# A change to a kernel

A Trainium2 kernel in raw Bass. Each change is traced through the code before it is run; then its result is given, and at the end why.

## The inputs

From the reference program:

~~~python
D_MODEL = 1024
BATCH = 1
SEQ = 512
DEPTH = 2
GRID_W = 64
CTX_LEN = 256
N_EVEN = (DEPTH + 1) // 2
N_ODD = DEPTH // 2
EPS = 1e-6
NA_HEADS = 8
NA_DH = 64
NA_W = NA_HEADS * NA_DH
NA_WIN_R = 8
NA_WIN_C = 16
DN_HEADS = 4
DN_DK = 128
DN_DV = 128
DN_QK_W = DN_HEADS * DN_DK
DN_W = DN_HEADS * DN_DV
DN_CONV_W = 2 * DN_QK_W + DN_W
DN_CONV = 5
DN_CHUNK = 64
MIX0_W = NA_W + DN_W
OFF_DN = 3 * NA_W
OFF_AB = OFF_DN + DN_CONV_W
OFF_Z = OFF_AB + 4 * DN_HEADS
IN0_W = OFF_Z + MIX0_W
HY_W = D_MODEL
HY_ORDER = 2
HY_DIRS = 2
HY_CONV = 3
HY_EMB = 33
HY_BANDS = (HY_EMB - 1) // 2
HY_FFN = 64
HY_TARGET = 1e-2
HY_DECAY_MIN = math.log(HY_TARGET) / 1.5
HY_DECAY_MAX = math.log(HY_TARGET) / 0.3
IN1_W = (HY_ORDER + 1) * HY_W + HY_W
N_MIXERS = 2
NORM_EPS = 1e-6
N_HEADS = 16
N_KV_HEADS = 4
HEAD_DIM = D_MODEL // N_HEADS
KV_GROUP = N_HEADS // N_KV_HEADS
Q_BLOCK = 128
ROPE_THETA = 10000.0
ROPE_PAIRS = HEAD_DIM // 4
RWKV_HEAD = 64
RWKV_HEADS = D_MODEL // RWKV_HEAD
def setup_inputs(seed=0):
    out = dict(first_inputs(seed))
    for name, value in second_inputs(seed + 1).items():
        if name != "x":
            out[name + "_2"] = value
    return out
def setup_inputs(seed=0):
    import zlib
    import numpy as np
    out = dict(_drawn_inputs(seed))
    spreads = {}
    factors = {'rwkv_k_k_2': 4.462, 'rwkv_ln_g_2': 4.603, 'rwkv_ln_b_2': 4.345}
    for name, (base, spread) in spreads.items():
        noise = np.random.default_rng([zlib.crc32(name.encode()), seed]).standard_normal(out[name].shape)
        drawn = base * np.exp(spread * noise) if base else spread * noise
        out[name] = jnp.asarray(drawn.astype(out[name].dtype))
    for name, factor in factors.items():
        out[name] = (out[name] * factor).astype(out[name].dtype)
    return out
~~~

## The kernel

This version passes the check below. Parts that the changes do not touch are left out, as marked.

~~~python
import math
from contextlib import ExitStack
import numpy as np
import concourse.bass as bass
from concourse import mybir
F32 = mybir.dt.float32
ALU = mybir.AluOpType
ACT = mybir.ActivationFunctionType
AX = mybir.AxisListType
ADD, SUB, MUL, MAX, MIN = ALU.add, ALU.subtract, ALU.mult, ALU.max, ALU.min
D = 1024
KT = 8
NX = 512
NC = 256
NT = NX + NC
RNG = ((0, NX), (NX, NC))
SLOT = 2048
# ... lines 18 to 20 left out
MEM = 49100
class Sig:
    def __init__(self, sem, owner):
        self.sem, self.owner, self.n, self.count = sem, owner, 0, {}
    def up(self, *key, by=1):
        self.n += by
        self.count[key] = self.n
        if self.owner is not None:
            self.owner.last = (self.sem, self.n)
        return self.sem, by
    def at(self, *key):
        return self.sem, self.count.get(key, 0)
class Quiet:
    def then_inc(self, *_):
        return self
    def wait_ge(self, *_):
        return self
# ... lines 38 to 43 left out
    def tensor_tensor(self, *_, **k):
        return self
    def tensor_scalar(self, *_, **k):
        return self
# ... lines 48 to 61 left out
    def dma_start(self, *_, **k):
        return self
# ... lines 64 to 66 left out
    def wait_ge(self, sem, value):
        assert value > 0 or isinstance(self.h, Quiet), (self.name, sem)
        if self.seen.get(id(sem), 0) < value:
            self.h.wait_ge(sem, value)
            self.seen[id(sem)] = value
class Core:
    def __init__(self, nc, es, ins):
        self.nc, self.es, self.ins = nc, es, ins
        self.mem = es.enter_context(nc.sbuf_tensor("mem", [128, MEM], F32))
# ... lines 76 to 82 left out
        self.pe, self.dve, self.act, self.pool, self.sp = (Eng(h, n) for h, n in zip(hs, ("pe", "dve", "act", "pool", "sp")))
        self.eng = {e.name: e for e in (self.pe, self.dve, self.act, self.pool, self.sp)}
        self.real, self.top = real, 0
# ... lines 86 to 89 left out
        self.ring = Ring(self, "slab", self.slots)
    def alloc(self, n):
        a = self.mem[:, self.top:self.top + n]
        self.top += n
        assert self.top <= MEM, self.top
        return a
    def a3(self, x, y):
        return self.alloc(x * y).rearrange("p (a b) -> p a b", b=y)
    def sig(self, name, owner=None):
        s = self.sigs.get(name)
        if s is None:
            s = self.sigs[name] = Sig(self.es.enter_context(self.nc.semaphore(name)), None)
        s.owner = self.eng[owner] if owner else None
        return s
# ... lines 104 to 118 left out
        at, out = MEM - sum(sizes), []
# ... lines 120 to 123 left out
class Ring:
    def __init__(self, K, name, slots, tag=0):
        self.tag = tag
        self.K, self.name, self.slots, self.fetched, self.taken, self.spent_at = K, name, slots, 0, 0, {}
# ... lines 128 to 136 left out
    def fetch(self, view, src):
        n, sp, m = self.fetched, self.K.sp, len(self.slots)
        self.fetched += 1
        for sig, key in self.spent_at.get(n - m, ()):
            sp.wait_ge(*sig.at(*key))
        sp.h.dma_start(view(self.slots[self.slot(n)]), src).then_inc(*self.landed(n).up(self.tag, n, by=16))
# ... lines 143 to 156 left out
        ins = e.h.matmul(out, l, r, start=(i == 0), stop=(i == n - 1))
    return ins
def weave(*streams):
    live = list(streams)
    while live:
        for g in list(live):
            try:
                next(g)
# ... lines 165 to 167 left out
def run(*streams):
    for _ in weave(*streams):
        pass
def bc(ap, n):
    return ap.unsqueeze(2).broadcast_to([128, ap.shape[1], n])
def bm(ap, n):
    return ap.unsqueeze(1).broadcast_to([128, n, ap.shape[1]])
# ... lines 175 to 182 left out
for _n, _c in (("c", 16), ("e_norm_g", 8), ("e_mod_b", 24), ("conv", 60), ("dn_g", 1), ("a_log", 8), ("dt_b", 8),
               ("o_norm_g", 8), ("o_mod_b", 24), ("hconv", 72), ("skip", 16), ("fin_g", 8), ("b1", 1), ("f1", 1),
               ("b2", 1), ("f2", 1),
               ("c2", 16), ("mod_b0", 48), ("mod_b1", 48), ("n1g0", 8), ("n1g1", 8), ("n2g0", 8), ("n2g1", 8), ("qg", 1), ("kg", 1),
               ("mix", 48), ("a0", 16), ("w0", 16), ("k_k", 8), ("k_a", 8), ("r_k", 8), ("ln_g", 8), ("ln_b", 8), ("final_g", 8)):
    _pv(_n, _c)
# ... lines 189 to 198 stand in the diff
        b = 1 << l
        t, s = i[:, None] // b, i[None, :] // b
        m = (t % 2 == 1) & (s == t - 1)
        ms.append(m.T if d else m)
    return ms
def const_pack():
    i = np.arange(128)
    c = np.zeros((128, _cnn), np.float32)
    def put(n, a):
        o, w = CN[n]
        c[:, o:o + w] = a
    put("ident", np.eye(128))
    put("ones", 1.0)
    bo = (i[:, None] // 64 == i[None, :] // 64).astype(np.float64)
    put("bones", bo)
    put("cent", np.eye(128) - bo / 64)
# ... lines 215 to 219 left out
    put("rope", P)
    put("mc0", i[:, None] <= i[None, :])
    put("mc1", i[:, None] >= i[None, :])
    for d in range(2):
        put(f"cm{d}", np.concatenate([m[:, 0:64] | m[:, 64:128] for m in level_masks(d)[:6]], axis=1))
    put("sel", i[:, None] % 32 == np.arange(2)[None, :])
    put("eps", np.array([1e-6, 128e-6, 64e-6, 64e-5, 1.0, 0.0, 0.0, 0.0])[None, :])
# ... lines 227 to 229 left out
def C(K, n, j=None, w=128):
    o, n_ = CN[n]
    return K.cn[:, o:o + n_] if j is None else K.cn[:, o + j * w:o + (j + 1) * w]
def PVC(K, n, j=0, w=1):
    o, _ = PV[n]
    return K.pvt[:, o + j:o + j + w]
EPS6, EPS128, EPS64, EPSGN, ONE = range(5)
def E_(K, i):
    o, _ = CN["eps"]
    return K.cn[:, o + i:o + i + 1]
def vacant(K, b):
    for sig, key in K.busy.get(b, ()):
        K.pe.wait_ge(*sig.at(*key))
def slabs(cols, mslab=2):
    nm = cols[1] // 128
    return [(cols[0] + m * 128, m, min(mslab, nm - m)) for m in range(0, nm, mslab)]
def linear_pe(K, tag, cols, act, ranges, banks, ev, beside=None, across=0):
    pe, lin, i = K.pe, K.sig("lin", "pe"), 0
    if across:
        (r0, rn), = ranges
        held = [K.take(kn(256)) for _ in range(across)]
        for j in range(2 * across):
            vacant(K, banks[j])
        for k in range(KT):
            x = act(k, r0, rn)
            for j in range(2 * across):
                ins = pe.h.matmul(K.ps[banks[j]][:, 0:rn], held[j // 2][1][:, k, j % 2 * 128:j % 2 * 128 + 128], x, start=k == 0, stop=k == KT - 1)
                if k == KT - 1:
                    ins.then_inc(*lin.up(tag, j))
# ... lines 259 to 264 stand in the diff
        for j in range(w):
            for (r0, rn) in ranges:
                b = banks[i % len(banks)]
                vacant(K, b)
                group(pe, K.ps[b][:, 0:rn], ((s[:, k, j * 128:(j + 1) * 128], act(k, r0, rn)) for k in range(KT)), KT).then_inc(*lin.up(tag, i))
                K.busy[b] = [(ev, (tag, i))]
                i += 1
                if beside:
                    next(beside, None)
        K.spent(n, lin, tag, i - 1)
def linear_sp(K, w, cols, beside=None, tiles=2, skip=0):
    for c, m, n in slabs(cols)[skip:]:
        K.fetch(kn(n * 128), wsrc(w, c, n * 128))
        for _ in range(tiles if beside else 0):
            next(beside, None)
# ... lines 280 to 282 left out
        for ri, (r0, rn) in enumerate(ranges):
# ... lines 284 to 286 left out
ALL = tuple(range(8))
def setup(K):
    K.busy = {}
    K.cn = K.alloc(_cnn)
    K.pvt = K.alloc(_pvn)
    K.xall = K.alloc(KT * NT)
    K.xt = K.xall[:, 0:KT * NX].rearrange("p (k n) -> p k n", n=NX)
    K.xc = K.xall[:, KT * NX:KT * NT].rearrange("p (k n) -> p k n", n=NC)
    rows = K.alloc(1024)
    K.rows, K.rowmem = [rows[:, 0:512], rows[:, 512:1024]], rows[:, 0:512]
    K.csmem, K.spare = K.alloc(512), K.alloc(1)
# ... lines 298 to 309 stand in the diff
            K.act.h.activation(K.cs[n][:, :, 0:2], PVC(K, n, 0, 16).rearrange("p (a b) -> p a b", b=2), ACT.Silu).then_inc(*gate.up(n))
    sp()
    for n in ("c", "c2"):
        K.dve.h.memset(K.cs[n], 0.0).then_inc(*zero.up(n))
    for e in (K.pe, K.dve, K.act, K.pool):
        e.wait_ge(*ld.at("pv"))
    act()
MODS = {"e_mod_b": ("e_mod_w", 24, "c"), "o_mod_b": ("o_mod_w", 24, "c"), "mod_b0": ("mod_w_2", 48, "c2"), "mod_b1": ("mod_w_2", 48, "c2")}
def mod_jobs(*parts):
    return [(n, m) for n, lo, hi in parts for m in range(lo, hi, 4)]
def mod_stream(K, banks, bq, jobs, ring=None):
    ring = ring or K.ring
# ... lines 322 to 326 left out
    row, out, gate = K.sig("mod_row", "dve"), K.sig("mod_out", "dve"), K.sig("gate", "act")
    kn4 = lambda b: b[:, 0:2048].rearrange("p (k n) -> p k n", n=512)
    bank = lambda i: banks[i % len(banks)]
    def pe():
        for i, q in plan:
            if i is not None:
# ... lines 333 to 336 left out
                for h in range(2):
                    c, s = ring.take(kn4)
# ... lines 339 to 352 left out
    def dve():
        for i, q in plan:
            if i is not None:
                n, m = jobs[i]
                K.dve.wait_ge(*mm.at(n, m, 1))
                if i >= 2:
                    K.dve.wait_ge(*turn.at(*jobs[i - 2]))
                K.dve.h.tensor_copy(K.rows[i % 2], K.ps[bank(i)]).then_inc(*row.up(n, m))
            if q is not None:
                n, m = jobs[q]
                K.dve.wait_ge(*turn.at(n, m))
                t = K.ps[bq][:, 0:8].rearrange("p (a b) -> p a b", b=2)
                K.dve.h.tensor_tensor(K.mv[n][:, m:m + 4, :], t, PVC(K, n, m, 4).unsqueeze(2).broadcast_to([128, 4, 2]), ADD).then_inc(*out.up(n, m))
            yield
    def sp():
        for i, _ in plan:
            if i is not None:
                n, m = jobs[i]
                w = K.ins[MODS[n][0]]
                w = w if len(w.shape) == 2 else w[int(n[-1])]
                for h in range(2):
                    ring.fetch(kn4, w[h * 512:h * 512 + 512, m * 128:m * 128 + 512].rearrange("(k p) n -> p k n", p=128))
            yield
# ... lines 376 to 380 left out
def scales(K, name, i_sh, i_sc, g, o=None):
    mv, sc = K.mv[name], K.sig("scales", "dve")
    o = K.a3(8, 2) if o is None else o
    for i in (i_sh, i_sc):
        K.dve.wait_ge(*modulated(K, name, i))
    K.dve.h.tensor_scalar(o, mv[:, i_sc * 8:i_sc * 8 + 8, :], 1.0, None, ADD).then_inc(*sc.up(g, 0))
    K.dve.wait_ge(*sc.at(g, 0))
    K.dve.h.tensor_tensor(o, o, PVC(K, g, 0, 8).unsqueeze(2).broadcast_to([128, 8, 2]), MUL).then_inc(*sc.up(g, 1))
    return *scaled(K, name, i_sh, o), (sc, (g, 1))
class Norm:
    def __init__(self, K, tag, src, ranges, ready, sq, acc, rs, banks, gain=None):
        self.K, self.tag, self.src, self.ready, self.sq, self.acc, self.rsb, self.banks = K, tag, src, ready, sq, acc, rs, banks
        self.R, self.gain = list(enumerate(ranges)), gain
        self.sqs, self.rs, self.out = K.sig("nrm_sq", "act"), K.sig("nrm_rs", "act"), K.sig("nrm_out", "act")
        self.sm, self.ml, self.pl = K.sig("nrm_sum", "pe"), K.sig("nrm_mul", "dve"), K.sig("nrm_acc", "pool")
    def sets(self):
        out = [((ri,), r0, rn, self.sq, self.acc, None) for ri, (r0, rn) in self.R]
        if self.gain:
            g, sq, acc, _ = self.gain
# ... lines 400 to 407 left out
    def part(k, sq, acc, r0, rn):
        return (sq[k % 2] if k else acc)[:, r0:r0 + rn]
    def squares(self):
        K, tag, sqs, pl, part = self.K, self.tag, self.sqs, self.pl, self.part
        for k in range(KT):
            for i, (name, r0, rn, sq, acc, g) in enumerate(self.sets()):
                sig, key = self.ready(0 if g else name[0], k)
                K.act.wait_ge(*sig.at(*key))
                if k >= 3:
                    K.act.wait_ge(*pl.at(tag, *name, k - 2))
                K.act.h.activation(part(k, sq, acc, r0, rn), self.src(k, r0, rn), ACT.Square, scale=g(k) if g else 1.0).then_inc(*sqs.up(tag, *name, k))
                if 0 < k < KT - 1:
                    K.pool.wait_ge(*sqs.at(tag, *name, k))
                    if k > 1:
                        K.pool.wait_ge(*pl.at(tag, *name, k - 1))
                    K.pool.h.tensor_tensor(part(0, sq, acc, r0, rn), part(0, sq, acc, r0, rn), part(k, sq, acc, r0, rn), ADD).then_inc(*pl.up(tag, *name, k))
    def sums(self):
        K, tag, sqs, sm, pl, part = self.K, self.tag, self.sqs, self.sm, self.pl, self.part
        K.act.h.activation(K.spare, C(K, "eps")[:, ONE:ONE + 1], ACT.Ln).then_inc(*sqs.up(tag, "table"))
        for last in (False, True):
            for i, (name, r0, rn, sq, acc, g) in enumerate(self.sets()):
                if last:
                    K.pe.wait_ge(*sqs.at(tag, *name, KT - 1))
                    K.pe.h.matmul(self.bank(i), C(K, "ones"), part(KT - 1, sq, acc, r0, rn), start=False, stop=True).then_inc(*sm.up(tag, *name))
# ... lines 432 to 437 left out
        for i, (name, r0, rn, *_) in enumerate(R):
            K.act.wait_ge(*sm.at(tag, *name))
# ... lines 440 to 442 left out
    def root(self, ss, q, *name):
        K, tag = self.K, self.tag
        K.act.h.activation(q, ss, ACT.Ln, bias=E_(K, EPS6), scale=1.0 / D).then_inc(*self.rs.up(tag, *name, 0))
        K.act.wait_ge(*self.rs.at(tag, *name, 0))
        K.act.h.activation(q, q, ACT.Exp, scale=-0.5).then_inc(*self.rs.up(tag, *name, 1))
    def chain(self):
        K, tag, V, ml, q, r = self.K, self.tag, self.K.dve, self.ml, self.gain[3], self.rsb
        V.wait_ge(*self.rs.at(tag, 0, 1))
        V.h.tensor_tensor(q, r, r, MUL).then_inc(*ml.up(tag, "s"))
        V.wait_ge(*self.sm.at(tag, "g"))
        V.wait_ge(*ml.at(tag, "s"))
        V.h.tensor_tensor(q, q, self.bank(len(self.R)), MUL).then_inc(*ml.up(tag, "t"))
        K.act.wait_ge(*ml.at(tag, "t"))
        self.root(q, q, "g")
        V.wait_ge(*self.rs.at(tag, "g", 1))
        V.h.tensor_tensor(q, q, r, MUL).then_inc(*ml.up(tag, "r"))
    def factors(self, e, ri):
        e.wait_ge(*self.rs.at(self.tag, ri, 1))
        r0, rn = self.R[ri][1]
        return self.rsb[:, r0:r0 + rn]
    def apply(self, dst, post, late=()):
        return apply_norm(self.K, self.tag, self.src, dst, [x for _, x in self.R], self.factors, post, late)
def apply_norm(K, tag, src, dst, ranges, factors, post, late, first=0):
    ml, out = K.sig("nrm_mul", "dve"), K.sig("nrm_out", "act")
    for sig, key in late:
        K.act.wait_ge(*sig.at(*key))
    for ri, (r0, rn) in sorted(enumerate(ranges), key=lambda x: x[0] != first):
        q = factors(K.dve, ri)
        for k in range(KT):
            K.dve.h.tensor_tensor(dst(k, r0, rn), src(k, r0, rn), q, MUL).then_inc(*ml.up(tag, ri, k))
            K.act.wait_ge(*ml.at(tag, ri, k))
            post(k, ri, dst(k, r0, rn)).then_inc(*out.up(tag, ri, k))
    def normed(k, r0, rn):
        K.pe.wait_ge(*out.at(tag, 1 if r0 else 0, k))
        return dst(k, r0, rn)
    return normed
def modulate(K, A, B):
    return lambda k, ri, d: K.act.h.activation(d, d, ACT.Identity, bias=B(k, ri), scale=A(k, ri))
def xt_ap(K):
    return lambda k, r0, rn: K.xt[:, k, 0:rn] if r0 == 0 else K.xc[:, k, 0:rn]
def XR(K, m, r0):
    return K.xt[:, m, :] if r0 == 0 else K.xc[:, m, :]
def residual(K, tag, name, gi, cols, ranges, banks, beside=None, ready=None):
    lin, ev = K.sig("lin", "pe"), K.sig("res", "dve")
    K.dve.wait_ge(*modulated(K, name, gi))
    for i, m, ri, r0, rn, p in linear_tiles(K, cols, ranges, banks):
# ... lines 489 to 493 left out
        K.dve.h.scalar_tensor_tensor(out=x, in0=p, scalar=K.mv[name][:, gi * 8 + m, ri:ri + 1], in1=x, op0=MUL, op1=ADD).then_inc(*ev.up(tag, i))
# ... lines 495 to 500 left out
def attention_memory(K):
    m = K.alloc(6144)
    S = [m[:, i * 768:i * 768 + 768] for i in range(4)]
    return {"all": m, "S": [S[0:2], S[2:4]], "pt": [m[:, 3072:4608], m[:, 4608:6144]],
            "st": [[K.alloc(2) for _ in range(2)] for _ in range(4)]}
def attend(K, tag, pairs, R, ready, bias_in=None):
    jobs = [(p, t) for p in range(len(pairs)) for t in range(pairs[p].nqt)]
    n = len(jobs)
    sc, tr, vl = K.sig("at_scores", "pe"), K.sig("at_turn", "pe"), K.sig("at_values", "pe")
# ... lines 510 to 512 left out
    of = lambda i: pairs[jobs[i][0]]
    groups = lambda i: (2 * of(i).nt + 3) // 4
    copier = lambda i, g: pd if g == groups(i) - 1 else pa
    before = [sum(groups(j) for j in range(i)) for i in range(n)]
# ... lines 517 to 530 left out
    def pe():
        for i in range(n + 2):
# ... lines 533 to 535 left out
            if i < n:
# ... lines 537 to 541 left out
                for j in range(len(parts[0])):
                    for o in range(2):
# ... lines 544 to 551 left out
                        if j == len(parts[0]) - 1:
                            ins.then_inc(*sc.up(tag, i, o))
# ... lines 554 to 587 left out
    def dve():
        V = K.dve
        for i in range(n + 2):
            if i < n:
                P, (p, t) = of(i), jobs[i]
                for o in range(2):
                    V.wait_ge(*sc.at(tag, i, o))
# ... lines 595 to 615 left out
        A = K.act
# ... lines 617 to 644 left out
    first = [next(j for j in range(n) if jobs[j][0] == p) for p in range(len(pairs))]
    return pe, dve, act, pool, first
SEQ_DN = [[4, 5, 0, 1, 2, 3], [5, 4, 3, 2, 1, 0]]
def even(K):
    I = K.ins
    mark0 = K.top
    K.id64 = K.alloc(64)
    own = K.sig("dve_own", "dve")
    K.dve.h.tensor_tensor(K.id64, C(K, "ident")[:, 0:64], C(K, "ident")[:, 64:128], ADD).then_inc(*own.up("id64"))
    ht = K.a3(KT, NT)
# ... lines 655 to 675 stand in the diff
    deltanet(K, ht, hap, ot)
    K.fence()
    K.top = mark1
    n = even_out(K, hap, ot)
    K.fence()
    K.top = mark0
    return n
def neighbourhood(K, ht, hap, ot):
    I, W = K.ins, K.ins["e_w_in"]
    qT, kT, vt = K.a3(4, NX), K.a3(4, NT), K.a3(6, 512)
    R = attention_memory(K)
    bias = [[K.alloc(1024).rearrange("p (a b) -> p a b", b=512) for _ in range(2)] for _ in range(2)]
    msk = K.alloc(512)
    hc = R["all"][:, 0:KT * NX].rearrange("p (k n) -> p k n", n=NX)
    cp = K.sig("hc_copy", "dve")
    lin, ea, ev = K.sig("lin", "pe"), K.sig("qk_copy", "act"), K.sig("v_copy", "dve")
    ldm, ldb, bad = K.sig("ld_mask"), [K.sig("ld_bias0"), K.sig("ld_bias1")], K.sig("bias_mask", "pool")
    mx = K.sig("at_max", "dve")
# ... lines 694 to 700 stand in the diff
        for c in range(2):
            n, s = K.take(kn(256))
            for tt in range(6):
                i = c * 6 + tt
                b = i % 8
                vacant(K, b)
# ... lines 707 to 709 left out
    def qkv_act():
        for i, m, ri, r0, rn, p in linear_tiles(K, (0, 512), RNG[:1], ALL):
            K.act.wait_ge(*lin.at("nq", i))
            K.act.h.activation(col(qT[:, m, 0:448]), by_col(p)[:, 8:64, :], ACT.Copy, scale=-0.125).then_inc(*ea.up("nq", i, 0))
            K.act.h.activation(col(qT[:, m, 448:512]), by_col(p)[:, 0:8, :], ACT.Copy, scale=-0.125).then_inc(*ea.up("nq", i))
        for i, m, ri, r0, rn, p in linear_tiles(K, (512, 512), RNG, ALL):
            K.act.wait_ge(*lin.at("nk", i))
            dst = kT[:, m, r0:r0 + rn]
            K.act.h.activation(dst if ri else col(dst), p if ri else by_col(p), ACT.Copy).then_inc(*ea.up("nk", i))
    def qkv_dve():
        for k in range(KT):
            K.dve.wait_ge(*K.sig("nrm_out", "act").at("e", 0, k))
            K.dve.h.tensor_copy(col(hc[:, k, :]), by_col(ht[:, k, 0:NX])).then_inc(*cp.up(k))
        for i in range(12):
            c, tt = i // 6, i % 6
# ... lines 725 to 731 stand in the diff
        K.sp.h.dma_start(msk, I["na_mask"]).then_inc(*ldm.up(by=16))
    def keys(p, o, t):
        k = kT[64 * o:64 * o + 64, p, :]
        win = k[:, t * 128:t * 128 + 256] if t < 3 else k[:, 0:NX].rearrange("p (a b) -> p a b", b=128)[:, 0:4:3, :]
        return [(0, win), (256, k[:, NX:NT])]
    def values(p, o, t, k):
# ... lines 738 to 745 left out
    at_pe, at_dve, at_act, at_pool, first = attend(K, "na", pairs, R, [(ea, ("nk", 7)), (ev, ("nv", 11))], lambda p, o: (bad, (p, o)))
    def bias_sp(p):
# ... lines 748 to 750 left out
        for o in range(2):
            K.sp.h.dma_start(bias[p % 2][o][:, :, 0:256], I["rpb"][2 * p + o].rearrange("p (a b) -> p a b", b=256)).then_inc(*ldb[p % 2].up(p, o, by=16))
# ... lines 753 to 768 left out
    def sp():
        mods = mod_sp()
        for i in range(18):
            if i in (5, 9):
                bias_sp((i + 3) // 4)
            next(mods, None)
# ... lines 775 to 777 left out
    qkv_sp()
    bias_sp(0)
    bias_sp(1)
    mod_pe, mod_dve, mod_sp = mod_stream(K, (7,), 7, mod_jobs(("e_mod_b", 16, 24), ("o_mod_b", 0, 24)))
    run(at_pe(), mod_pe())
    run(at_dve(), mod_dve())
    run(at_act())
# ... lines 785 to 791 stand in the diff
    ea = K.alloc(8)
    GC, EGC, GL, E2, EGL = (K.alloc(48).rearrange("p (d t h) -> p d t h", d=2, h=4) for _ in range(5))
    mark2 = K.top
    delta_inputs(K, ht, hap, qT, kT, kt, vt)
    delta_gates(K, ht, G, BE, AB, T1, T2, ea, GC, EGC, GL, E2, EGL)
    K.fence()
    K.top = mark2
    delta_scan(K, ot, hap, qT, kT, kt, vt, G, BE, GC, EGC, E2, EGL)
def delta_inputs(K, ht, hap, qT, kT, kt, vt):
    W = K.ins["e_w_in"]
    XP, CP = NX + 4, NC + 4
    pad = [K.alloc(XP + CP) for _ in range(2)]
    cv = [K.alloc(NT) for _ in range(4)]
    sq = [K.alloc(NT) for _ in range(3)]
    rs = [K.alloc(NT) for _ in range(2)]
    zero, lin, ones, tr = K.sig("dn_pad0", "pool"), K.sig("lin", "pe"), K.sig("dn_ones", "pe"), K.sig("dn_turn", "pe")
# ... lines 808 to 810 left out
    ranges = lambda j: RNG[:1] if j < 4 else RNG
# ... lines 812 to 832 left out
    def sums(j):
        for ri, (r0, rn) in enumerate(ranges(j)):
            b = 4 + ri
            vacant(K, b)
            K.pe.wait_ge(*sil.at(j, 1))
            K.pe.h.matmul(K.ps[b][:, 0:rn], C(K, "ones"), sq[j % 3][:, r0:r0 + rn], start=True, stop=True).then_inc(*ones.up(j, ri))
            K.busy[b] = [(nrm, (j, ri))]
    def pe():
        for j in range(14):
            if j < 12:
                if j % 2 == 0:
                    c, s = K.take(kn(256))
                for ri, (r0, rn) in enumerate(ranges(j)):
                    b = (num[j] + ri) % 4
                    vacant(K, b)
                    group(K.pe, K.ps[b][:, 0:rn], [(s[:, k, (j % 2) * 128:(j % 2) * 128 + 128], hap(k, r0, rn)) for k in range(KT)]).then_inc(*lin.up("dc", j, ri))
# ... lines 849 to 855 left out
    def act():
        for j in range(14):
# ... lines 858 to 866 left out
            if 0 <= j - 1 < 12 and kind(j - 1) != "v":
# ... lines 868 to 870 left out
                for ri, (r0, rn) in enumerate(ranges(i)):
                    K.act.wait_ge(*ones.at(i, ri))
# ... lines 873 to 878 left out
            if j < 12:
# ... lines 880 to 882 left out
                if kind(j) != "v":
                    K.act.wait_ge(*sil.at(j, 0))
                    if j >= 3:
                        K.act.wait_ge(*ones.at(j - 3, len(ranges(j - 3)) - 1))
                    K.act.h.activation(sq[j % 3][:, 0:n], c[:, 0:n], ACT.Square).then_inc(*sil.up(j, 1))
    def dve():
        for j in range(14):
# ... lines 890 to 894 left out
            if 0 <= j - 1 < 8:
# ... lines 896 to 898 left out
                K.dve.h.tensor_tensor((qT if i < 4 else kT)[:, i % 4, 0:n], cv[i % 4][:, 0:n], rs[i % 2][:, 0:n], MUL).then_inc(*qk.up(i))
# ... lines 900 to 910 left out
    def sp():
        for j in range(0, 12, 2):
            K.fetch(kn(256), wsrc(W, 1536 + j * 128, 256))
# ... lines 914 to 918 left out
def delta_gates(K, ht, G, BE, AB, T1, T2, ea, GC, EGC, GL, E2, EGL):
    W = K.ins["e_w_in"]
    mm, va, dv = K.sig("gt_mm", "pe"), K.sig("gt_act", "act"), K.sig("gt_dve", "dve")
    def pe():
# ... lines 923 to 928 left out
        K.busy[4] = [(dv, ("ab",))]
        for d in range(2):
# ... lines 931 to 934 left out
            K.pe.h.matmul(K.ps[b][:, 24:48], C(K, "ones"), G[:, :, 4 * d:4 * d + 4], start=True, stop=True).then_inc(*mm.up("gc", d))
            K.busy[b] = [(dv, ("gl", d))]
    def act():
# ... lines 938 to 941 left out
        K.act.h.activation(T2, T2, ACT.Exp, scale=-1.0).then_inc(*va.up("exp"))
        K.act.wait_ge(*va.at("exp"))
        K.act.h.activation(T2, T2, ACT.Ln, bias=E_(K, ONE)).then_inc(*va.up("ln"))
        K.act.h.activation(ea, PVC(K, "a_log", 0, 8), ACT.Exp).then_inc(*va.up("ea"))
# ... lines 946 to 950 left out
    def dve():
# ... lines 952 to 955 left out
        V.h.tensor_tensor(T1, AB[:, :, 0:8], bm(PVC(K, "dt_b", 0, 8), 6), ADD).then_inc(*dv.up("t1"))
# ... lines 957 to 959 left out
        V.wait_ge(*va.at("ea"))
        V.wait_ge(*dv.at("max"))
        V.h.tensor_tensor(T1, T1, T2, ADD).then_inc(*dv.up("sp"))
        V.wait_ge(*dv.at("sp"))
        V.h.tensor_tensor(T1, T1, bm(ea, 6), MUL).then_inc(*dv.up("mul"))
# ... lines 965 to 977 left out
def delta_scan(K, ot, hap, qT, kT, kt, vt, G, BE, GC, EGC, E2, EGL):
# ... lines 979 to 987 left out
    S = K.rows
# ... lines 989 to 995 left out
    on = lambda e: slice(64 * e, 64 * e + 64)
    part = lambda ap, r, c: h3(ap)[on(r), :, on(c)]
# ... lines 998 to 1004 left out
    def unit_pe(d, i):
# ... lines 1006 to 1009 left out
        K.pe.h.matmul(K.ps[a], C(K, "ones"), gm[d], start=True, stop=True).then_inc(*pr.up(d, i, "gate"))
        K.busy[a] = [(ux, (d, i, "x"))] + ([(ex, (d, i, "qs"))] if x else [])
# ... lines 1012 to 1015 left out
        K.busy[b] = [(ux, (d, i, "L"))]
# ... lines 1017 to 1031 left out
        K.busy[c] = [(inv.cp, (inv.key, "T", 6))]
# ... lines 1033 to 1039 left out
        K.busy[a] = [(inv.cp, (inv.key, "P", 6))]
# ... lines 1041 to 1048 left out
    def unit_dve(d, i):
# ... lines 1050 to 1068 left out
        for e in range(2):
            K.dve.h.tensor_tensor(m3(Lc[d])[on(e)], part(kk, e, e), part(em[d], e, e), MUL).then_inc(*ux.up(d, i, "L", e))
        K.dve.h.tensor_tensor(m3(Lo[d])[on(s)], part(kk, s, q), part(em[d], s, q), MUL).then_inc(*ux.up(d, i, "L"))
# ... lines 1072 to 1083 left out
        for e in (s, q):
            K.dve.h.tensor_tensor(part(ub[d][i % 2], e, e), m3(RI[d]["U"])[on(e)], strength(d, tt, on(e), 64), MUL).then_inc(*ux.up(d, i, "ub", e))
# ... lines 1086 to 1103 left out
        K.act.h.activation(em[d], em[d], ACT.Exp, scale=-1.0).then_inc(*ex.up(d, i, "em"))
# ... lines 1105 to 1121 left out
    def unit_pool(d, i):
# ... lines 1123 to 1136 left out
        steps = inv.pool([(scl, (d, i, "L"))])
# ... lines 1138 to 1142 left out
        for _ in range(10):
# ... lines 1144 to 1167 left out
        K.busy[b] = [(cs, (d, i, "v2"))] + ([(cvn, (d, i))] if x else [])
# ... lines 1169 to 1183 left out
        K.busy[b] = [(cs, (d, i, "S"))]
# ... lines 1185 to 1211 left out
            V.h.tensor_tensor(S[d], K.ps[7], sd[d], ADD).then_inc(*cs.up(d, i, "S"))
        else:
            V.h.tensor_copy(S[d], K.ps[7]).then_inc(*cs.up(d, i, "S"))
# ... lines 1215 to 1233 left out
        for _ in range(8 * d):
# ... lines 1235 to 1244 left out
    def z_pe():
        for m in range(4):
# ... lines 1247 to 1249 left out
            group(K.pe, K.ps[m % 3], ((w[:, k, m % 2 * 128:m % 2 * 128 + 128], hap(k, 0, NX)) for k in range(KT)), KT).then_inc(*zl.up("ez0", m))
# ... lines 1251 to 1271 left out
        for _ in range(n):
# ... lines 1273 to 1279 left out
    K.od_done = [(cs, written[tt]) for tt in range(4)]
def delta_norm(K, ot, gm):
    sq, sm, gn = K.sig("dnn_act", "act"), K.sig("dnn_sum", "pe"), K.sig("dnn_out", "dve")
    def pe():
        for h in range(4):
            vacant(K, h)
            K.pe.wait_ge(*sq.at(h, 0))
            K.pe.h.matmul(K.ps[h], C(K, "ones"), gm[h], start=True, stop=True).then_inc(*sm.up(h))
            K.busy[h] = [(sq, (h, 1))]
    def act():
        for sig, key in K.od_done:
            K.act.wait_ge(*sig.at(*key))
        for h in range(4):
            K.act.h.activation(gm[h], ot[:, 4 + h, :], ACT.Square).then_inc(*sq.up(h, 0))
        for h in range(4):
            K.act.wait_ge(*sm.at(h))
            K.act.h.activation(gm[h], K.ps[h], ACT.Ln, bias=E_(K, EPS6), scale=1.0 / 128).then_inc(*sq.up(h, 1))
            K.act.wait_ge(*sq.at(h, 1))
            K.act.h.activation(gm[h], gm[h], ACT.Exp, scale=-0.5).then_inc(*sq.up(h, 2))
    def dve():
        for h in range(4):
            K.dve.wait_ge(*sq.at(h, 2))
            K.dve.h.scalar_tensor_tensor(out=ot[:, 4 + h, :], in0=ot[:, 4 + h, :], scalar=PVC(K, "dn_g"), in1=gm[h], op0=MUL, op1=MUL).then_inc(*gn.up(h))
# ... lines 1303 to 1306 left out
def gate_and_out(K, tag, wz, zcols, wo, src, sil, mod, mods=None, banks=ALL, m0=0, ready=None):
    zs, zm, lin = K.sig("z_silu", "act"), K.sig("z_mul", "dve"), K.sig("lin", "pe")
    hap, x_ready = mod
    m_pe, m_dve, m_sp = [g() for g in mods] if mods else (None,) * 3
# ... lines 1311 to 1316 left out
    def act():
        for i, m, ri, r0, rn, p in linear_tiles(K, zcols, RNG[:1], banks):
            K.act.wait_ge(*lin.at(tag + "z", i))
            if i >= 2:
                K.act.wait_ge(*zm.at(tag, m0 + i - 2))
            K.act.h.activation(sil[i % 2], p, ACT.Silu).then_inc(*zs.up(tag + "z", i))
    def dve():
        for i in range(8 - m0):
            K.dve.wait_ge(*zs.at(tag + "z", i))
            if ready:
                K.dve.wait_ge(*ready.at(i))
            K.dve.h.tensor_tensor(src[:, m0 + i, :], src[:, m0 + i, :], sil[i % 2], MUL).then_inc(*zm.up(tag, m0 + i))
            if m_dve:
                next(m_dve, None)
        if x_ready:
            K.dve.wait_ge(*x_ready[0].at(*x_ready[1]))
    def sp():
        c, _, n = slabs(zcols)[0]
        K.fetch(kn(n * 128), wsrc(wz, c, n * 128))
        K.settle(K.sp)
        for _ in range(2 if m_sp else 0):
            next(m_sp, None)
        linear_sp(K, wz, zcols, m_sp, skip=1)
        linear_sp(K, wo, (0, 1024), m_sp)
# ... lines 1341 to 1345 left out
def even_out(K, hap, ot):
    I = K.ins
    lx = K.sig("ld_x")
    K.act.h.dma_start(K.xt, I["x"]).then_inc(*lx.up(1, by=16))
    ring = Ring(K, "mslab", [K.alloc(SLOT) for _ in range(4)])
    sil = [K.alloc(512) for _ in range(2)]
    m_pe, m_dve, m_sp = mod_stream(K, (7,), 7, mod_jobs(("mod_b0", 0, 24)), ring)
    net = FilterNetwork(K)
    def with_net(steps, layer):
        for i, _ in enumerate(steps()):
# ... lines 1356 to 1409 left out
        self.K = K
        m = K.mem[:, FILT:FILT + 1664]
        self.w = [m[0:33, 0:64], m[0:64, 64:128]]
        fe, h1, K.h2 = (m[:, 128 + 512 * i:640 + 512 * i] for i in range(3))
        self.src, self.dst, self.tmp = [fe[0:33, :], h1[0:64, :]], [h1[0:64, :], K.h2[0:64, :]], [K.h2[0:64, :], fe[0:64, :]]
        self.sn, self.sa, self.ff = K.sig("hy_sine", "dve"), K.sig("hy_sin", "act"), K.sig("hy_ffn", "pe")
        self.ld = [K.sig(f"ld_ffn{i}") for i in range(3)]
# ... lines 1417 to 1419 left out
        K = self.K
# ... lines 1421 to 1426 left out
        K.busy[l] = [(self.sn, (l, 0))]
    def dve(self, l):
        K = self.K
        f, b = (PVC(K, f"{n}{l + 1}")[0:64, :] for n in "fb")
        K.dve.wait_ge(*self.ff.at(l))
        sine_dve(K, l, self.dst[l], K.ps[l][0:64, :], f, b, self.tmp[l])
    def act(self, l):
        self.K.act.wait_ge(*self.sn.at(l, 5))
        self.K.act.h.activation(self.dst[l], self.dst[l], ACT.Sin).then_inc(*self.sa.up(l))
def hyena(K, norm):
    I = K.ins
# ... lines 1438 to 1441 left out
    ht = K.a3(KT, NX)
# ... lines 1443 to 1447 left out
    A, B, tsc = scales(K, "o_mod_b", 0, 1, "o_norm_g")
    hap = norm.apply(lambda k, r0, rn: ht[:, k, r0:r0 + rn], modulate(K, A, B), [tsc])
    sq = [K.alloc(512), K.rowmem]
# ... lines 1451 to 1454 left out
    lc = K.sig("ld_ctx")
    K.sp.wait_ge(*mix[0].at(*mix[1]))
    K.sp.h.dma_start(K.xc, I["ctx_2"]).then_inc(*lc.up(2, by=16))
    s0, s1, acc, rs, g0, g1, gacc, grs, c0, c1, cacc, crs = K.tail(*(512,) * 8, *(256,) * 4)
# ... lines 1459 to 1465 left out
    K.top = mark0
    return nx, nc
def long_convolutions(K, ht, yo, F, Fi, Fh, h2, xs, sq, hap, lf):
    I, wi = K.ins, K.ins["o_w_in"]
# ... lines 1470 to 1483 left out
    fl, cv, gc, ml, mx = (K.sig(n, "dve") for n in ("hy_filt", "hy_conv", "hy_Gc", "hy_mul", "hy_mix"))
# ... lines 1485 to 1491 left out
    order = {}
    for it, hf, o in rounds:
        for part in tiles[it]:
# ... lines 1495 to 1709 left out
    def sp():
        for it, hf, o in rounds:
            K.fetch(lambda b: b[:, 0:2048].rearrange("p (k n) -> p k n", n=512), I["win"][:, hf * 512:hf * 512 + 512].rearrange("(k p) n -> p k n", p=128))
            for d in range(2):
                c = (o * 2 + d) * 1024 + hf * 512
                K.fetch(lambda b: b[0:64, 0:512], I["o_ffn_w3"][:, c:c + 512])
            conv_sp(hf, o, tiles[it][0])
            conv_sp(hf, o, tiles[it][1])
# ... lines 1718 to 1730 left out
class Seven:
    def __init__(self, K, tag, i, kt, w, mem, operand, out, bank):
        self.K, self.key, self.kt, self.w, self.operand, self.out, self.bank = K, (tag, i), kt, w, operand, out, bank
        p = i % 2
        self.ps = {n: K.ps[b][:, 0:w] for n, b in bank.items()}
        self.before = (tag, i - 2) if i >= 2 else None
        self.S_free = (tag, i - len(mem["S"])) if i >= len(mem["S"]) else None
        self.S = [mem["S"][i % len(mem["S"])][:, n * 512:n * 512 + kt * 128].rearrange("p (j n) -> p j n", n=128) for n in range(4)]
        self.p1, self.u2, self.u3 = mem["p1"][p][:, 0:w], mem["u2"][:, 0:w], mem["u3"][:, 0:w]
        self.pr, self.sm = K.sig("sv_prod", "pe"), K.sig("sv_sum", "pool")
# ... lines 1741 to 1746 left out
        K, key = self.K, self.key
# ... lines 1748 to 1754 left out
        K.busy[self.bank[n]] = [(self.cp, (key,)) if n == 1 else (self.ou, (key, {2: "11", 3: "12", 4: "21", 5: "22", 6: "u2", 7: "u3"}[n]))]
        if n == 4:
            K.ring.spent(self.n, self.pr, key, 4)
    def sums(self):
        K, key, S, P, sm = self.K, self.key, self.S, self.K.pool, self.sm
        a = self.a
        P.wait_ge(*K.ring.landed(self.n).at(K.ring.tag, self.n))
        if self.S_free:
            P.wait_ge(*self.pr.at(self.S_free, 7))
        P.h.tensor_tensor(S[0], a(2, 1), a(2, 2), ADD).then_inc(*sm.up(key, 5))
        P.h.tensor_tensor(S[2], a(1, 1), a(2, 1), SUB).then_inc(*sm.up(key, 7))
        P.wait_ge(*sm.at(key, 5))
        P.h.tensor_tensor(S[1], S[0], a(1, 1), SUB).then_inc(*sm.up(key, 6))
        P.wait_ge(*sm.at(key, 6))
        P.h.tensor_tensor(S[3], a(1, 2), S[1], SUB).then_inc(*sm.up(key, 3))
    def first(self):
        K, key = self.K, self.key
# ... lines 1772 to 1776 left out
        K, key, V, ou, pr, ps, out = self.K, self.key, self.K.dve, self.ou, self.pr, self.ps, self.out
# ... lines 1778 to 1805 left out
def halves(ranges):
# ... lines 1807 to 1810 left out
    for ri, x0, at, n in halves(ranges)[h]:
        x = XR(K, m, ranges[ri][0])[:, x0:x0 + n]
        K.dve.h.scalar_tensor_tensor(out=x, in0=src[:, at:at + n], scalar=K.mv[name][:, col + m, ri:ri + 1], in1=x, op0=MUL, op1=ADD).then_inc(*res.up(*key, m, h, ri))
# ... lines 1814 to 1818 left out
    order = seven_order(4)
# ... lines 1820 to 1826 left out
    def act():
        for u in units:
            u.first()
# ... lines 1830 to 1834 left out
    def dve():
        K.dve.wait_ge(*modulated(K, name, gi))
        for sig, key in ready:
            K.dve.wait_ge(*sig.at(*key))
        for i, u in enumerate(units):
            for n in RESULTS:
                u.result(n)
                K.dve.wait_ge(*sv.at(u.key, n))
                added(K, (tag,), name, gi * 8, 2 * i + int(n[0]) - 1, ranges, int(n[1]) - 1, out[n])
# ... lines 1844 to 1849 left out
def ffn(K, l, ranges, norm):
    I = K.ins
# ... lines 1852 to 1855 left out
    ht = K.a3(KT, total)
# ... lines 1857 to 1859 left out
    mem = {"S": [K.alloc(2048) for _ in range(2)], "p1": [K.alloc(w) for _ in range(2)], "u2": K.alloc(w), "u3": K.alloc(w)}
# ... lines 1861 to 1863 left out
    A, B, tsc = scales(K, name, 3, 4, f"n2g{l}")
# ... lines 1865 to 1877 left out
        sig = td if n in (4, 7) else tp
# ... lines 1879 to 1893 left out
    order = seven_order(len(plan))
# ... lines 1895 to 1907 left out
    def act():
        for i, (kind, c, j, m, u) in enumerate(units):
            if i != 1:
                u.first()
            if i == 0:
                units[1][4].first()
            if kind == "g":
                for n in RESULTS:
                    K.act.wait_ge(*sv.at(u.key, n))
                    K.act.h.activation(sg[n], sg[n], ACT.Silu).then_inc(*sil.up(tag, m, n))
    def sums():
# ... lines 1919 to 1967 left out
    def sp():
        rows = lambda c, n: wd[c * 1024:c * 1024 + n * 256, :]
        for kind, c, j, m, u in units:
            if kind == "d":
                K.fetch(lambda b, n=j: b[:, 0:n * 512].rearrange("p (k n) -> p k n", n=256), wsrc(rows(c, j), m * 256, 256))
            else:
                K.fetch(kn(256), wsrc(wg if kind == "g" else wu, m * 256, 256))
# ... lines 1975 to 1981 left out
    acc, rs = K.tail(total, total)
# ... lines 1983 to 1985 left out
    K.top = mark
    return n
def attention(K, nx, nc):
    I = K.ins
    mark1 = K.top
    ht = K.a3(KT, NT)
# ... lines 1992 to 1994 left out
    lr = [K.sig("ld_cos"), K.sig("ld_sin")]
# ... lines 1996 to 1998 left out
    A, B, tsc = scales(K, "mod_b0", 0, 1, "n1g0", ax)
    sc, g = tsc[0], PVC(K, "fin_g", 0, 8).unsqueeze(2)
    K.dve.wait_ge(*sc.at(*tsc[1]))
    K.dve.h.tensor_tensor(ax[:, :, 0:1], ax[:, :, 0:1], g, MUL).then_inc(*sc.up("fin_g"))
    def factors(e, ri):
        if ri:
            return nc.factors(e, 0)
        e.wait_ge(*nx.ml.at("f1", "r"))
        return nx.gain[3]
    hap = apply_norm(K, "a", xt_ap(K), lambda k, r0, rn: ht[:, k, r0:r0 + rn], RNG, factors, modulate(K, A, B), [(sc, ("fin_g",))], 1)
# ... lines 2009 to 2012 left out
    K.top = markr
# ... lines 2014 to 2024 left out
    at_pe, at_dve, at_act, at_pool, _ = attend(K, "at", pairs, R, [])
# ... lines 2026 to 2033 left out
    mem = {"S": [K.alloc(2048) for _ in range(2)], "p1": [four[0][3], four[1][3]], "u2": four[2][3], "u3": four[3][3]}
# ... lines 2035 to 2061 left out
    K.top = mark1
    return ffn(K, 0, RNG, n)
def attention_inputs(K, ht, qT, kT, vt, cos, sin, lr, hap):
    I = K.ins
    sq, rs, bb, cc = ([K.alloc(512) for _ in range(2)] for _ in range(4))
    lin, sm, rp = K.sig("lin", "pe"), K.sig("qk_sum", "pe"), K.sig("qk_rope", "pe")
# ... lines 2068 to 2166 left out
def rwkv(K, norm):
# ... lines 2168 to 2171 left out
    K.dve.h.tensor_tensor(id64, C(K, "ident")[:, 0:64], C(K, "ident")[:, 64:128], ADD).then_inc(*own.up("id64r"))
    mark1 = K.top
    rwkv_inputs(K, hw, ha, hg, norm)
    K.fence()
    K.top = mark1
    Scan(K, hw, ha, hg, id64).run()
    yo_done = K.sig("fi_out", "dve")
    lx, res = K.sig("ld_x"), K.sig("res", "dve")
# ... lines 2180 to 2196 left out
    K.top = mark0
# ... lines 2198 to 2205 left out
def rwkv_inputs(K, hw, ha, hg, norm):
    I = K.ins
# ... lines 2208 to 2210 left out
    mem = {"S": [K.alloc(2048)], "p1": [r[:, 0:384] for r in K.rows], "u2": K.alloc(384), "u3": K.alloc(384)}
    A, B, tsc = scales(K, "mod_b1", 0, 1, "n1g1")
# ... lines 2213 to 2217 left out
    W = I["rwkv_wrkv_2"]
# ... lines 2219 to 2221 left out
    order = seven_order(4)
# ... lines 2223 to 2234 left out
        tag, _, _, cols, rngs, _ = jobs[n]
        return (pr, (units[n][3].key, 4)) if n in units else (lin, (tag, cols // 128 * len(rngs) - 1))
    def neighbours(e, sig, k):
        for ri, (r0, rn) in enumerate(RNG):
# ... lines 2239 to 2244 left out
        _, j, _, _, rngs, _ = jobs[n]
        w = rngs[-1][0] + rngs[-1][1]
        K.dve.h.scalar_tensor_tensor(out=mixes[n % 2][:, k, 0:w], in0=xx[:, k, 0:w], scalar=PVC(K, "mix", j * 8 + k), in1=u[:, k, 0:w], op0=MUL, op1=ADD).then_inc(*lp.up(j, k))
    def normed(k, q):
        for ri, (r0, rn) in enumerate(RNG):
# ... lines 2250 to 2302 left out
        for n, (tag, j, _, cols, rngs, _) in enumerate(jobs):
# ... lines 2304 to 2321 left out
        for n, (tag, j, _, cols, rngs, to) in enumerate(jobs):
# ... lines 2323 to 2344 left out
    def sp(t):
        for tag, j, w, cols, rngs, _ in jobs:
            linear_sp(K, w, (0, cols))
        for i in range(t - 4, t):
            K.sp.wait_ge(*st[i % 4].at(i))
# ... lines 2350 to 2355 left out
        self.K, self.key, self.before, self.R, self.lane, self.d = K, key, before, R, lane, d
# ... lines 2357 to 2362 left out
        K, key, R = self.K, self.key, self.R
# ... lines 2364 to 2401 left out
    def dve(self, b):
        K, key, n = self.K, self.key, self.np
        U = self.R["U"]
        K.dve.wait_ge(*self.pr.at(key, "t"))
        K.dve.h.tensor_tensor(m3(U[:, 0:self.n]), bm(self.id64, 2 * n), m3(K.ps[b + 1][:, 0:self.n]), SUB).then_inc(*self.u.up(key, 0))
        yield
        for l in range(1, 6):
            yield
            K.dve.wait_ge(*self.pr.at(key, "u", l))
            K.dve.wait_ge(*self.u.at(key, l - 1))
            K.dve.h.tensor_tensor(split(U, n), split(U, n), both(K, b, n), SUB).then_inc(*self.u.up(key, l))
            yield
    def act(self, b):
        K, key, n = self.K, self.key, self.np
        yield
        for l in range(1, 6):
            K.act.wait_ge(*self.pr.at(key, "v", l))
            K.act.h.activation(self.R["T"][:, 0:self.n], K.ps[b + 2][:, 0:self.n], ACT.Copy).then_inc(*self.cp.up(key, "T", l))
            K.act.wait_ge(*self.pr.at(key, "p", l))
            K.act.h.activation(split(self.R["P"], n), both(K, b, n), ACT.Copy).then_inc(*self.cp.up(key, "P", l))
            yield
            yield
# ... lines 2424 to 2455 left out
class Scan:
    def __init__(self, K, hw, ha, hg, id64):
        self.K, self.hw, self.ha, self.hg, self.id64 = K, hw, ha, hg, id64
        pools = [[K.xall, KT * NT, 0], [K.wmem[:, 2 * BUF:], NSLOT * SLOT - 2 * BUF, 0], [K.rows[1], 512, 0], [K.csmem, 512, 0]]
        def sc(n):
# ... lines 2461 to 2472 left out
        for d in range(2):
            L = {"kr": sc(2 * NT), "kd": sc(NT), "b": sc(NT), "kk": sc(1024), "lr": sc(1024)}
# ... lines 2475 to 2488 left out
    def run(self):
        K = self.K
        own = K.sig("pool_own", "pool")
        K.pool.h.memset(self.rst, 1.0).then_inc(*own.up("rst", 0))
        K.pool.wait_ge(*own.at("rst", 0))
        K.pool.h.memset(m3(self.rst)[:, :, 0:1], 0.0).then_inc(*own.up("rst"))
        for f, w, z in ((self.front_pe, self.work_pe, self.finish_pe), (self.front_act, self.work_act, self.finish_act),
                        (self.front_dve, self.work_dve, self.finish_dve), (self.front_pool, self.work_pool, self.finish_pool)):
            run(f(0))
            for hp in range(9):
                streams = ([z(hp - 1)] if hp else []) + ([weave(w(hp, 0), w(hp, 1))] if hp < 8 else []) + ([self.later(f(hp + 1))] if hp < 7 else [])
                run(*streams)
        self.loads()
# ... lines 2502 to 2514 left out
    def loaded(self, hp):
        return self.ld[hp % 2].at(hp)
    def part(self, hp):
# ... lines 2518 to 2613 left out
    def front_dve(self, hp):
# ... lines 2615 to 2632 left out
        for d in range(2):
            L = self.lane[d]
# ... lines 2635 to 2667 left out
    def front_pool(self, hp):
# ... lines 2669 to 2672 left out
        for d in range(2):
            L = self.lane[d]
# ... lines 2675 to 2693 left out
    def inverse(self, hp, d, x):
        K, L = self.K, self.lane[d]
# ... lines 2696 to 3094 left out
~~~

## The check

Each version is built for the chip and then run in the instruction-level simulator with its race detector on. The run must end, and the outputs must be finite and agree with the reference within bounds. A version can fail by a data race, a semaphore race, a deadlock, NaN or inf, wrong values, a read of memory that it has not written, or a refusal by the build. The simulator fills memory that was never written with NaN and refuses most reads of bytes that still belong to an earlier tile.

## Change 1, to the kernel above

~~~diff
--- before.py
+++ after.py
@@ -189,10 +189,11 @@
 PVN = _pvn
 CN = {}
 _cnn = 0
-for _n, _c in (("ident", 128), ("ones", 128), ("bones", 128), ("cent", 128), ("rope", 128), ("mc0", 128), ("mc1", 128),
-               ("cm0", 384), ("cm1", 384), ("eps", 8), ("sel", 2), ("sm", 256)):
+for _n, _c in (("ident", 128), ("ones", 128), ("eps", 8), ("sel", 2), ("bones", 128), ("cent", 128), ("rope", 128), ("mc0", 128),
+               ("mc1", 128), ("cm0", 384), ("cm1", 384), ("sm", 256)):
     CN[_n] = (_cnn, _c)
     _cnn += _c
+CN_FIRST = CN["bones"][0]
 def level_masks(d):
     i, ms = np.arange(128), []
     for l in range(7):
@@ -259,6 +260,8 @@
                     K.busy[banks[j]] = [(ev, (tag, j))]
                     if j % 2:
                         K.spent(held[j // 2][0], lin, tag, j)
+            if beside:
+                next(beside, None)
         i = 2 * across
     for c, m, w in slabs(cols)[across:]:
         n, s = K.take(kn(w * 128))
@@ -298,12 +301,11 @@
     K.cs = {n: K.csmem[:, j * 256:j * 256 + 256].rearrange("p (a b) -> p a b", b=32) for j, n in enumerate(("c", "c2"))}
     K.mv = {n: K.a3(nt, 2) for n, (_, nt, _) in MODS.items()}
     ld, gate, zero = K.sig("ld_const"), K.sig("gate", "act"), K.sig("cs_zero", "dve")
-    lx, lc = K.sig("ld_x"), K.sig("ld_ctx")
+    lx = K.sig("ld_x")
     def sp():
-        K.sp.h.dma_start(K.cn, K.ins["consts"]).then_inc(*ld.up("cn", by=16))
+        K.sp.h.dma_start(K.cn[:, 0:CN_FIRST], K.ins["consts"][:, 0:CN_FIRST]).then_inc(*ld.up("cn", by=16))
         K.sp.h.dma_start(K.pvt, K.ins["pv"]).then_inc(*ld.up("pv", by=16))
         K.sp.h.dma_start(K.xt, K.ins["x"]).then_inc(*lx.up(0, by=16))
-        K.sp.h.dma_start(K.xc, K.ins["ctx"]).then_inc(*lc.up(0, by=16))
     def act():
         for n in ("c", "c2"):
             K.act.wait_ge(*zero.at(n))
@@ -655,21 +657,73 @@
     ot = K.a3(KT, NX)
     o = K.a3(8, 2)
     A, B = scaled(K, "e_mod_b", 0, o)
-    loaded = lambda ri, k: (K.sig("ld_ctx" if ri else "ld_x"), (0,))
+    mod = modulate(K, A, B)
+    mark1 = K.top
+    ring = Ring(K, "mslab", [K.alloc(SLOT) for _ in range(4)], "e")
+    K.top = mark1
     mem = ot.rearrange("p k n -> p (k n)")
-    n = Norm(K, "e", xt_ap(K), RNG, loaded, [mem[:, 0:768], mem[:, 768:1536]], mem[:, 1536:2304], mem[:, 2304:3072], (2, 4))
-    m_pe, m_dve, m_sp = mod_stream(K, (0, 1), 3, mod_jobs(("e_mod_b", 0, 16)))
-    steps = m_pe()
+    lx, lc, lr = K.sig("ld_x"), K.sig("ld_ctx"), K.sig("ld_rest")
+    sc, ml, out = K.sig("scales", "dve"), K.sig("nrm_mul", "dve"), K.sig("nrm_out", "act")
+    sq, acc, rs = [mem[:, 0:768], mem[:, 768:1536]], mem[:, 1536:2304], mem[:, 2304:3072]
+    n = Norm(K, "e", xt_ap(K), RNG[:1], lambda ri, k: (lx, (0,)), sq, acc, rs, (7,))
+    nc = Norm(K, "ec", xt_ap(K), RNG[1:], lambda ri, k: (lc, (0,)), sq, acc, rs, (7,))
+    halves = [mod_stream(K, (4, 5), 6, mod_jobs(("e_mod_b", 4 * j, 4 * j + 4), ("e_mod_b", 8 + 4 * j, 12 + 4 * j)), ring) for j in range(2)]
+    tile = lambda k: ht[:, k, 0:NX]
+    def hap(k, r0, rn):
+        K.pe.wait_ge(*out.at("ec" if r0 else "e", 0, k))
+        return ht[:, k, r0:r0 + rn]
+    def sp():
+        run(halves[0][2]())
+        linear_sp(K, I["e_w_in"], (0, 512))
+        run(halves[1][2]())
+        K.sp.h.dma_start(K.xc, I["ctx"]).then_inc(*lc.up(0, by=16))
+        K.sp.h.dma_start(K.cn[:, CN_FIRST:], I["consts"][:, CN_FIRST:]).then_inc(*lr.up(by=16))
+    def factors(j):
+        for m in (4 * j, 8 + 4 * j):
+            K.dve.wait_ge(*K.sig("mod_out", "dve").at("e_mod_b", m))
+        part = o[:, 4 * j:4 * j + 4, :]
+        K.dve.h.tensor_scalar(part, K.mv["e_mod_b"][:, 8 + 4 * j:12 + 4 * j, :], 1.0, None, ADD).then_inc(*sc.up("e", j, 0))
+        K.dve.wait_ge(*sc.at("e", j, 0))
+        K.dve.h.tensor_tensor(part, part, PVC(K, "e_norm_g", 4 * j, 4).unsqueeze(2).broadcast_to([128, 4, 2]), MUL).then_inc(*sc.up("e", j, 1))
+    def dve():
+        steps = halves[0][1]()
+        next(steps)
+        q = n.factors(K.dve, 0)
+        for j in range(2):
+            for k in range(4 * j, 4 * j + 4):
+                K.dve.h.tensor_tensor(tile(k), K.xt[:, k, :], q, MUL).then_inc(*ml.up("e", 0, k))
+            if j == 0:
+                for _ in steps:
+                    pass
+                factors(0)
+        run(halves[1][1]())
+        factors(1)
+    def act():
+        for j in range(2):
+            K.act.wait_ge(*sc.at("e", j, 1))
+            for k in range(4 * j, 4 * j + 4):
+                K.act.wait_ge(*ml.at("e", 0, k))
+                mod(k, 0, tile(k)).then_inc(*out.up("e", 0, k))
+    def beside():
+        steps = halves[1][0]()
+        yield
+        for _ in range(3):
+            next(steps)
+            yield
+        yield
+        nc.sums()
+        yield
     n.squares()
-    for _ in range(3):
-        next(steps)
+    steps = halves[0][0]()
+    next(steps)
     n.sums()
     run(steps)
-    run(m_dve())
-    run(m_sp())
-    scales(K, "e_mod_b", 0, 1, "e_norm_g", o)
-    hap = n.apply(lambda k, r0, rn: ht[:, k, r0:r0 + rn], modulate(K, A, B), [(K.sig("scales", "dve"), ("e_norm_g", 1))])
-    mark1 = K.top
+    sp()
+    dve()
+    act()
+    nc.squares()
+    linear_pe(K, "nq", (0, 512), hap, RNG[:1], ALL, K.sig("qk_copy", "act"), beside(), across=2)
+    apply_norm(K, "ec", xt_ap(K), lambda k, r0, rn: ht[:, k, r0:r0 + rn], RNG[1:], nc.factors, lambda k, ri, d: mod(k, 1, d), [])
     neighbourhood(K, ht, hap, ot)
     K.fence()
     K.top = mark1
@@ -694,7 +748,6 @@
     by_col = lambda ap: ap.rearrange("p (r c) -> p c r", c=64)
     col = lambda ap: ap.rearrange("p (c r) -> p c r", r=8)
     def qkv_pe():
-        linear_pe(K, "nq", (0, 512), hap, RNG[:1], ALL, ea)
         linear_pe(K, "nk", (512, 512), hap, RNG, ALL, ea)
         tile = lambda k, tt: (hc if tt < 4 else ht)[:, k, tt * 128:tt * 128 + 128]
         K.pe.wait_ge(*cp.at(KT - 1))
@@ -725,7 +778,6 @@
             K.dve.wait_ge(*lin.at("nv", i))
             K.dve.h.tensor_copy(vt[:, tt, c * 256:(c + 1) * 256], K.ps[i % 8][:, 0:256]).then_inc(*ev.up("nv", i))
     def qkv_sp():
-        linear_sp(K, W, (0, 512))
         linear_sp(K, W, (512, 512))
         for c in range(2):
             K.fetch(kn(256), wsrc(W, 1024 + c * 256, 256))
@@ -785,7 +837,8 @@
     run(bias_pool(), at_pool())
     sp()
 def deltanet(K, ht, hap, ot):
-    I, W = K.ins, K.ins["e_w_in"]
+    for e in (K.pe, K.dve, K.act, K.pool):
+        e.wait_ge(*K.sig("ld_rest").at())
     qT, kT = K.a3(4, NX), K.a3(4, NT)
     kt, vt = K.a3(6, 512), K.a3(6, 512)
     G, BE, AB, T1, T2 = K.a3(6, 8), K.a3(6, 8), K.a3(6, 16), K.a3(6, 8), K.a3(6, 8)
~~~

### Trace

1. Hunks, in diff order.
- Constant table: `ident`, `ones`, `eps`, `sel` come first; `CN_FIRST` = 128+128+8+2 = 266.
- `linear_pe`: one `next(beside, None)` per k in the `across` branch.
- `setup`: loads `cn[:, 0:266]` only; the `ctx` load and its `ld_ctx` signal go.
- `even`: a four-slot `mslab` ring with tag "e" at `mark1`; two norms, "e" (x) and "ec" (ctx), both on bank 7; two mod streams on banks 4, 5 with turn bank 6; query projection "nq" on banks 0 to 3; `ld_rest` for the other constants.
- `neighbourhood`: the "nq" matmuls and fetches leave it.
- `deltanet`: waits on `ld_rest`; `I, W` removed.

2. Constants. `put` and `C` both go through `CN[n]`, so moving names moves writer and reader together. The engines wait on `ld.at("pv")`, value 32 on a semaphore raised by 16 for each of two DMAs, so 32 means both landed. The Trainium skill's DMA page says only the full count shows that all data has landed. Columns 266 onward arrive under `ld_rest`, value 16. Is any read earlier? The printed uses before `deltanet` are `ident` (id64), `ones` and `eps` (norm), all below 266. PE, DVE, ACT and Pool wait for it at the head of `deltanet`. The bodies of `attend` and parts of the mod stream are left out, so a read there cannot be excluded by line. `sig(...).at()` has the key `()`, which `up(by=16)` also uses.

3. Context load. `lc.up(0, by=16)` moves to `even`, with the same key. The only printed consumer of key `(0,)` is the ready function of `nc`, on ACT. It follows half 1's fetches on SP, which wait for PE to finish half 0's slabs. Half 0 needs x, weights and `gate`, never ctx, so no cycle starts there.

4. Ring "e": each job fetches two slabs, so half 0 fetches n=0..3 and half 1 fetches n=4..7. In `fetch`, n=4 looks up `spent_at[0]`. Is it filled when that Python line runs? `run(steps)` for half 0's PE comes before `sp()`, so it is. The main ring's "nq" fetches are its first two and need no spent slot. Tag "e" separates the keys from `even_out`'s `mslab` ring, tag 0. The slot mapping is left out.

5. Ring memory. 4·2048 = 8192 floats at `mark1`, then `K.top = mark1`. In `neighbourhood` the same bytes become qT (2048), kT (3072) and vt (3072), again exactly 8192. Can ACT write qT while PE still reads a slab? ACT waits on `lin.at("nq", i)`, raised at k=7. All half 1 matmuls are issued from `beside` at k=1..3, and the Trainium skill's TensorE page states that matmuls complete in program order. PE itself waited for the slabs' landing. kT and vt come later still. The overlap is ordered.

6. Mod halves. The jobs are m=0, 8 then m=4, 12. `factors(0)` waits for 0 and 8, reads mv tiles 8..11 and writes o 0..3; the shift tiles 0..3 come from job 0. `factors(1)` waits for 4 and 12 likewise. ACT waits `sc.at("e", j, 1)`, raised after both, so A and B are present for the tiles k=4j..4j+3. In-place steps have waits: `sc ("e", j, 0)` precedes the multiply.

7. Buffers shared by the two streams. The guard `if i >= 2` never fires in a two-job stream. Does half 1 overwrite `K.rows[0]` early? DVE drained half 0, including both `turn` waits, before `factors(0)`, and half 1 follows in DVE program. Banks 4, 5 and 6 on PE: the first `hap(0)` wait needs `out("e",0,0)`, which needs `sc("e",0,1)`, which follows DVE's reads of row banks and turn bank for 0 and 8. So half 1's writes are ordered even without a per-stream guard.

8. `beside` against k. Trip k=0 creates the generator; k=1, 2, 3 run three mod steps; k=4 nothing; k=5 `nc.sums()`; k=6 and 7 nothing. PE's `hap(4)` needs half 1's results, so all its PE steps must be out by k=3. A plan of mm 4; mm 12 with turn 4; turn 12 has exactly three entries. The plan's construction is left out; a lag of two would leave a turn unissued. That line cannot be settled from the print.

9. Cycle test at k=5. `nc.sums` makes PE wait for ctx squares. Those are on ACT after half 1's `mod`, which waits for DVE's half 1, whose PE work was issued by k=3. ctx comes after the half 1 fetches on SP. Everything needed precedes the wait.

10. Bank 7. `nc.sums` overwrites the sum that ACT's Ln read for "e". PE has waited `out("e",0,5)`, which needs `ml`, which needs DVE's wait on `rs("e",0,1)`; that follows the Ln. Banks 0 to 3 hold open accumulation groups while banks 4 to 7 are written. The Trainium skill's PSUM page limits a first-matmul clear to its own 2 KiB bank, so the partial sums survive.

11. Norm scratch. "e" uses columns 0:512 of `sq`, `acc`, `rs`; "ec" uses 512:768 through `r0`. Total 3072 of 4096 floats in `ot`. `apply_norm` for "ec" has ri=0; its post calls `mod(k, 1, d)`, selecting ctx's modulation column, and `hap` waits "ec", 0. Sources follow `r0`: xc for 512.

12. `linear_pe` with `across=2`: slabs (0,512) are two, both held; four outputs at banks 0..3, index j = m. `qkv_act` still reads "nq" i=0..3 in that order. ACT's emitted order is e-modulate, ctx squares, ctx root, ctx modulate, then qT copies. No PE matmul before ctx's root waits on a qT copy; the "nk" `vacant` comes afterwards.

13. Removed names: the printed rest of `deltanet` uses neither `I` nor `W`, and `setup` no longer uses `lc`. Local `halves` shadows the global only inside `even`. Other callers of `across` are left out.

14. No printed line yields a fault. The riskiest new access is qT written over ring "e"; the wait `lin.at("nq", i)` after PE's last slab read closes it. What remains is the unprinted plan length, where three entries fit the code's pattern. The forecast is that the version passes.

Verdict before the run: it passes the check (chance of passing: 77 in 100).

### Result

The version passed the check. It also gave the right result on a Trainium2 chip.

## Why change 1 passed

A near version failed with a data race:

~~~text
RaceCondition: Single-core race (core 0)
WRITE(mem) without proper synchronization with prior op WRITE(mem) that updates mslab0 to 16, but this WRITE only waited on mslab0 >= 0. Both are SDMA packets (numbered per (queue, engine) ring, over the whole run, in the order their producers registered them): prior is packets on HWDGE queue of SP (qSPDynamicHW) engines 0,1,2,3,4,5,6,7,8,9,10,11,12,13,14,15 (#3 on engine 0); current is packets on HWDGE queue of SP (qSPDynamicHW) engines 0,1,2,3,4,5,6,7,8,9,10,11,12,13,14,15 (#9 on engine 0): same ring (engine 0), but no packet from #3 up to (not including) #9 carries DMB or WB, and a bit on t [cut]
[cut]
~~~

From that version to this one:

~~~diff
--- before.py
+++ after.py
@@ -714,5 +714,4 @@
         nc.sums()
         yield
-    sp()
     n.squares()
     steps = halves[0][0]()
@@ -720,4 +719,5 @@
     n.sums()
     run(steps)
+    sp()
     dve()
     act()
~~~

The place where this change could most easily break is the reuse of the four-slot `mslab` ring tagged "e". Half 0 fetches slabs 0 to 3 and half 1 fetches slabs 4 to 7 into the same slots. `fetch` guards a reused slot only by what the Python tables hold when it runs: `for sig, key in self.spent_at.get(n - m, ()): sp.wait_ge(*sig.at(*key))`. For n=4 and m=4 that is `spent_at.get(0, ())`, and an empty entry emits no wait at all.

In this version `run(steps)` traces half 0's PE program before `sp()` is called, so the ring entries exist and SP waits for PE's last use before refilling a slot.

The near version differs only in calling `sp()` before `n.squares()`, ahead of half 0's PE steps. The lookup then finds nothing, and the refill goes out bare. The message shows two SP writes to `mem`, the prior one raising `mslab0` to 16, the later one having waited only on `mslab0 >= 0`: likely slab 4 over slab 0. The rule is the code's own trace order; the Trainium skill's DMA page adds that two DMAs on one queue are not ordered without a completion wait.

The trace in hindsight. The forecast was right. Step 4 decided it: it asked whether `spent_at[0]` is filled when the fetch is traced and closed it with `run(steps)` coming before `sp()`, the very order the near version broke. Step 14 ranked qT over the ring as riskiest; the near run points to the refill inside the ring instead. Steps 4, 8 and 13 rested on left-out lines: the slot mapping, the plan of `mod_stream` and other callers of `across`. The pass settles step 8's doubt for this run: the three entries issued by k=3 were enough for the run to end with right values.

To carry over. When a ring's refill waits come from a table filled while another engine's program is traced, check that the consumer's tracing call precedes the producer's call that reuses the slots.
